# A change to a kernel

A Trainium2 kernel in Tile. Each change is traced through the code before it is run; then its result is given, and at the end why.

## The inputs

From the reference program:

~~~python
D_MODEL = 1024
BATCH = 1
SEQ = 512
DEPTH = 1
DEC_BATCH = 8
DEC_SEQ = 1
PAST_LEN = 4096
PAGE_SIZE = 128
MIX_WIDTH = D_MODEL
N_HEADS = 8
QK_NOPE = 64
QK_ROPE = 32
V_DIM = 64
MLA_WIDTH = N_HEADS * V_DIM
Q_RANK = D_MODEL // 4
KV_RANK = D_MODEL // 8
CHUNK = 128
N_CG = 8
CG_WIDTH = MIX_WIDTH - MLA_WIDTH
CG_DIM = CG_WIDTH // N_CG
D_FF = 2816
CONV_W = 3
PLE_DIM = 256
ROPE_THETA = 10000.0
EPS = 1e-6
Q_BLOCK = 128
SCALE = (QK_NOPE + QK_ROPE) ** -0.5
OFF_KV = Q_RANK
OFF_KR = Q_RANK + KV_RANK
OFF_U = OFF_KR + QK_ROPE
OFF_V = OFF_U + CG_WIDTH
IN_WIDTH = OFF_V + CG_WIDTH
kernel_name = 'hybrid_mla_chunkmlp_convffn_ple_step'
~~~

The reference program's inputs, by name, type and shape:

~~~text
x_prompt: float32 [1, 512, 1024]
x_sample: float32 [8, 1, 1024]
cache_ckv: float32 [1, 320, 128, 128]
cache_krope: float32 [1, 320, 128, 32]
state_conv: float32 [1, 8, 2, 5632]
page_table: int32 [8, 32]
p_prompt: float32 [1, 1, 512, 256]
p_sample: float32 [1, 8, 1, 256]
attn_norm_w: float32 [1, 1024]
w_in: float32 [1, 1024, 1440]
q_norm_w: float32 [1, 256]
w_uq: float32 [1, 256, 768]
q_nope_norm_w: float32 [1, 64]
q_rope_norm_w: float32 [1, 32]
kv_norm_w: float32 [1, 128]
k_rope_norm_w: float32 [1, 32]
w_uk: float32 [1, 128, 8, 64]
k_nope_norm_w: float32 [1, 64]
w_uv: float32 [1, 128, 8, 64]
w_s: float32 [1, 8, 128, 128]
b_s: float32 [1, 8, 128]
w_o: float32 [1, 1024, 1024]
ffn_norm_w: float32 [1, 1024]
w_ff_in: float32 [1, 1024, 5632]
conv_w: float32 [1, 3, 5632]
conv_b: float32 [1, 5632]
w_ff_out: float32 [1, 2816, 1024]
ple_norm_w: float32 [1, 1024]
w_ple_gate: float32 [1, 1024, 1024]
w_ple_proj: float32 [1, 256, 1024]
ple_post_norm_w: float32 [1, 1024]
~~~

## The kernel

This version passes the check below. Parts that the changes do not touch are left out, as marked.

~~~python
from contextlib import ExitStack
import concourse.bass as bass
import concourse.tile as tile
from concourse import mybir
from concourse._compat import with_exitstack
F32 = mybir.dt.float32
F32R = mybir.dt.float32r
BF16 = mybir.dt.bfloat16
I32 = mybir.dt.int32
U32 = mybir.dt.uint32
AF = mybir.ActivationFunctionType
ALU = mybir.AluOpType
AX = mybir.AxisListType
PSUM = bass.MemoryType.PSUM
D = 1024
T = 512
B = 8
NT = T + B
HT = NT // 2
DN = 64
DR = 32
DQ = DN + DR
R = 128
NPG = 32
NPOOL = 320
PAGE = 128
CGW = 512
NFF = 22
SCALE = float(DQ) ** -0.5
EPS = 1e-6
NCONST = 1389
NEARLY = 685
NEG = -1.0e30
NU = 20
NW = 9
NWR = 3
NG = 10
NAT = 8
KRQ = 4
SGS = (59, 60, 62, 63)
EF = 3
PF = 2
@with_exitstack
def trunk_step(ctx: ExitStack, tc: tile.TileContext, I, O):
    nc = tc.nc
    cp = ctx.enter_context(tc.tile_pool(name="cp", bufs=1))
    up = ctx.enter_context(tc.tile_pool(name="up", bufs=1))
    pmm = ctx.enter_context(tc.tile_pool(name="pmm", bufs=3, space=PSUM))
    pms = ctx.enter_context(tc.tile_pool(name="pms", bufs=2, space=PSUM))
    uid = [0]
    def nm(s):
        uid[0] += 1
        return f"{s}_{uid[0]}"
    def U(dt=F32):
        return up.tile([128, 1040], dt, tag="U", name=nm("u"), bufs=NU)
    def W(dt=F32):
        return up.tile([128, 1024], dt, tag="W", name=nm("w"), bufs=NW)
    def WR(dt=F32):
        return up.tile([128, 1024], dt, tag="WR", name=nm("wr"), bufs=NWR)
    def G(dt=F32):
        return up.tile([128, 520], dt, tag="G", name=nm("g"), bufs=NG)
    def A(dt=F32):
        return up.tile([128, 520], dt, tag="A", name=nm("a"), bufs=NAT)
    def Q(dt=F32):
        return up.tile([128, 512], dt, tag="sq", name=nm("sq"), bufs=3)
    def S(w=16, dt=F32):
        return up.tile([128, w], dt, tag=f"s{w}", name=nm("s"), bufs=10 if w == 16 else 1)
    def const(shape, dt, name):
        return cp.tile(shape, dt, tag=name, name=name)
    def mm():
        return pmm.tile([128, 2, 512], F32, tag="mm", name=nm("mm"))
    def ms():
        return pms.tile([128, 512], F32, tag="ms", name=nm("ms"))
    def u3(t, a, b):
        return t[:, 0:a * b].rearrange("p (a b) -> p a b", a=a)
    def pair(n, dt=F32):
        return [u3(U(dt), 2, NT) for _ in range(n)]
# ... lines 78 to 81 left out
    def take(n):
        off[0] += n
        return cst[:, off[0] - n:off[0]]
# ... lines 85 to 105 left out
    def sub(dl, src, dh, eng="v"):
        return (nc.vector if eng == "v" else nc.gpsimd).tensor_sub(dl, src, dh.bitcast(F32))
    def split(dh, dl, src, scale=None, h="a", l="v"):
        if h == "a":
            if scale is None:
                nc.scalar.copy(dh, src)
            else:
                nc.scalar.activation(dh, src, AF.Copy, scale=scale)
        else:
            nc.vector.tensor_copy(dh, src)
        if scale is None:
            sub(dl, src, dh, l)
        else:
            nc.vector.scalar_tensor_tensor(dl, src, scale, dh.bitcast(F32), op0=ALU.mult, op1=ALU.subtract)
    def mm3(out, lh, ll, rh, rl, start, stop):
        nc.tensor.matmul(out, lh, rh, start=start, stop=False)
        nc.tensor.matmul(out, lh, rl, start=False, stop=False)
        return nc.tensor.matmul(out, ll, rh, start=False, stop=stop)
    def mm_cols(out, lhsT, rhs, start=True, stop=True):
        for q in range(0, 128, 32):
            r = nc.tensor.matmul(out[q:q + 32], lhsT[:, q:q + 32], rhs, start=start, stop=stop, tile_position=(0, q))
        return r
    def newton(out, var, y0, t):
        nc.vector.scalar_tensor_tensor(t, var, -0.5, t, op0=ALU.mult, op1=ALU.mult)
        nc.vector.scalar_tensor_tensor(out, t, 1.5, y0, op0=ALU.add, op1=ALU.mult)
    def rsqrt_big(out, var, y0, t):
        nc.scalar.activation(y0, var, AF.Ln)
        nc.scalar.activation(y0, y0, AF.Exp, scale=-0.5)
        nc.scalar.activation(t, y0, AF.Square)
        newton(out, var, y0, t)
    def rsqrt_small(out, var, y, t):
        nc.vector.tensor_scalar(y.bitcast(I32), var.bitcast(I32), 1, None, op0=ALU.arith_shift_right)
        nc.vector.tensor_scalar(y.bitcast(I32), y.bitcast(I32), -1.0, float(0x5F3759DF), op0=ALU.mult, op1=ALU.add)
        for i in range(3):
            nc.vector.tensor_mul(t, y, y)
            newton(out if i == 2 else y, var, y, t)
# ... lines 142 to 144 left out
    wtiles = []
    def wq_add(src, w, l="v", scale=None, tile_=W, parts=1):
        cuts = [(i * w // parts, (i + 1) * w // parts) for i in range(parts)]
        wunits.append((src, l, scale or [None] * parts, tile_, cuts))
        return len(wunits) - 1
    def wload(i):
        while len(wraw) <= i:
            src, _, _, _, cuts = wunits[len(wraw)]
            wraw.append(WR())
            for a, b in cuts if len(wraw) == 1 else [(0, cuts[-1][1])]:
                nc.sync.dma_start(wraw[-1][:, a:b], src[:, a:b])
    def wget(i, ahead=3):
        while len(wtiles) < min(i + 1 + ahead, len(wunits)):
            n = len(wtiles)
            wload(n)
            _, l, scale, tile_, cuts = wunits[n]
            wh, wl = tile_(F32R), tile_(F32R)
            for (a, b), sc in zip(cuts, scale):
                split(wh[:, a:b], wl[:, a:b], wraw[n][:, a:b], scale=sc, l=l)
            wsrc[n], wraw[n] = wraw[n], None
            wtiles.append((wh, wl))
        return wtiles[i]
    k_qkr = [wq_add(I["w_qkr"][j], 832, tile_=U, parts=1 if j else 2) for j in range(4)]
    k_uq = [wq_add(I["w_uq"][j], 768, scale=[g_q[:, i:i + 1] for i in range(2)], parts=2) for j in range(2)]
    k_u = [wq_add(I["w_u"][m], 1024) for m in range(4)]
    k_v = [wq_add(I["w_v"][j], 1024) for j in range(4)]
    class Norm:
        def __init__(self):
            self.acc = None
        def add(self, src):
            q = G()
            nc.scalar.activation(q, src, AF.Square)
            if self.acc is None:
                self.acc = q
            else:
                nc.vector.tensor_add(self.acc, self.acc, q)
        def finish(self, out):
            var, y0, t = G(), G(), G()
            for b in range(2):
                bs = slice(b * HT, (b + 1) * HT)
                ps = ms()
                nc.tensor.matmul(ps[:, 0:HT], ones, self.acc[:, bs], start=True, stop=True)
                nc.vector.tensor_scalar(var[:, bs], ps[:, 0:HT], 1.0 / D, EPS, op0=ALU.mult, op1=ALU.add)
            rsqrt_big(out, var, y0, t)
    nc.scalar.preload_act_table_set("natural_log_exp_and_others")
    TOK = [(0, 128), (128, 128), (256, 128), (384, 128), (512, 8)]
    ORD = (4, 0, 1, 2, 3)
    ps = ms()
# ... lines 193 to 198 left out
    rstd_b = const([128, NT], F32, "rstd_b")
    rtok = const([128, 5], F32, "rtok")
    nc.gpsimd.memset(rtok, 1.0)
    xs = up.tile([128, 256], F32, tag="ss", name="xs", bufs=2).rearrange("p (k t) -> p k t", k=8)
    ps4 = mm()
# ... lines 204 to 218 left out
    for j in range(4):
        xr.append([A(), A()])
        for i in range(2):
            nc.sync.dma_start(xr[j][i], I["xT"][j][:, i])
# ... lines 223 to 225 left out
    for j in range(4):
        h_, v = pair(2, F32R)
        for i in range(2):
            g = g_at[:, 2 * j + i:2 * j + i + 1]
            nc.scalar.activation(h_[:, i], xr[j][i], AF.Copy, scale=g)
            nc.gpsimd.tensor_scalar(xs[:, 2 * j + i], xr[j][i][:, NT - 32:NT], g, None, op0=ALU.mult)
            nc.vector.scalar_tensor_tensor(v[:, i], xr[j][i], g, h_[:, i].bitcast(F32), op0=ALU.mult, op1=ALU.subtract)
        xh.append(h_)
        xl.append(v)
        wz.append(wget(k_qkr[j], 0))
        for i in range(2):
            n0.add(xr[j][i])
# ... lines 238 to 242 left out
    def u_mm(m):
        wh, wl = wget(k_u[m], 1)
        wh, wl = u3(wh, 8, 128), u3(wl, 8, 128)
        ps = mm()
        for kt in range(8):
            j, i = kt // 2, kt % 2
            for b in range(2):
                bs = slice(b * HT, (b + 1) * HT)
                mm3(ps[:, b, 0:HT], wh[:, kt], wl[:, kt], xh[j][:, i, bs], xl[j][:, i, bs], kt == 0, kt == 7)
        uT[m] = A()
        nc.vector.tensor_mul(u3(uT[m], 2, HT), ps[:, :, 0:HT], u3(rstd_b, 2, HT))
        nc.scalar.activation(uT[m], uT[m], AF.Gelu_apprx_tanh)
    sqs = [S(), S()]
    for ssq in sqs:
# ... lines 257 to 282 left out
    ps = ms()
    for t, (t0, n) in enumerate(TOK):
        nc.tensor.matmul(ps[:n, 2 * t:2 * t + 2], rstd_b[0:1, t0:t0 + n], ones[0:1, 0:2], start=True, stop=True)
    nc.vector.tensor_copy(rtok[:, 0:4], ps[:, 0:8].rearrange("p (t a) -> p t a", a=2)[:, :, 0])
    nc.vector.tensor_copy(rtok[:8, 4:5], ps[:8, 8:9])
    rs3 = S()
    def t3(s):
        return s[:, 0:15].rearrange("p (t i) -> p t i", t=5)
    rtok3 = rtok.unsqueeze(2).to_broadcast([128, 5, 3])
    nc.vector.tensor_mul(t3(rs3), rtok3, inv_n.unsqueeze(1).to_broadcast([128, 5, 3]))
    nc.vector.tensor_mul(t3(rs3), t3(rs3), rtok3)
# ... lines 294 to 304 left out
    ct_h, ct_l = (up.tile([128, NT], F32R, tag="P2", name=nm("ct"), bufs=2) for _ in range(2))
    def rope_tables(dst, g):
        nc.vector.tensor_mul(dst[:, :, 0:32], rope_t[:, :, 0:32], g.unsqueeze(1).to_broadcast([128, 5, 32]))
        nc.vector.tensor_mul(dst[:, :, 32:48], rope_t[:, :, 32:48], g[:, 16:32].unsqueeze(1).to_broadcast([128, 5, 16]))
        nc.vector.tensor_mul(dst[:, :, 48:64], rope_t[:, :, 48:64], g[:, 0:16].unsqueeze(1).to_broadcast([128, 5, 16]))
    def rope(dst, src, cos, sn, a, b, eng=nc.vector):
        eng.tensor_mul(a, src, cos)
        eng.tensor_mul(b[:, :, 0:16], src[:, :, 16:32], sn[:, :, 0:16])
        eng.tensor_mul(b[:, :, 16:32], src[:, :, 0:16], sn[:, :, 16:32])
        eng.tensor_add(dst, a, b)
# ... lines 315 to 317 left out
    kra = G()
    u_mm(0)
    for ts_, ssq in zip(((4, 0, 1), (2, 3)), sqs):
        y0, tt, comb = S(), S(), S()
        lo, hi = (0, 15) if 4 in ts_ else (6, 12)
        nc.vector.tensor_mul(ssq[:, lo:hi], ssq[:, lo:hi], rs3[:, lo:hi])
        nc.vector.tensor_scalar(ssq[:, lo:hi], ssq[:, lo:hi], EPS, None, op0=ALU.add)
        rsqrt_small(comb[:, lo:hi], ssq[:, lo:hi], y0[:, lo:hi], tt[:, lo:hi])
        nc.vector.tensor_mul(t3(comb)[:, lo // 3:hi // 3], t3(comb)[:, lo // 3:hi // 3],
                             rtok[:, lo // 3:hi // 3].unsqueeze(2).to_broadcast([128, (hi - lo) // 3, 3]))
        for t in ts_:
            t0, n = TOK[t]
            k = t * 3
            z = zr[t]
            nc.vector.tensor_scalar(z[:, 0:256], z[:, 0:256], comb[:, k:k + 1], None, op0=ALU.mult)
            nc.vector.scalar_tensor_tensor(ctok[:, t], z[:, 256:384], comb[:, k + 1:k + 2], g_kv, op0=ALU.mult, op1=ALU.mult)
            nc.vector.tensor_scalar(kra[:, t * 32:t * 32 + 32], z[:, 384:416], comb[:, k + 2:k + 3], None, op0=ALU.mult)
            pt_ = ms()
            for i in range(2):
                nc.tensor.transpose(pt_[:, i * 128:i * 128 + n], z[:n, i * 128:(i + 1) * 128], ident[:n, :n])
            nc.tensor.transpose(pt_[:, 256:256 + n], ctok[:n, t], ident[:n, :n])
            q = G(F32R)
            qv = q[:, 0:512].rearrange("p (a i n) -> p a i n", a=2, i=2)[:, :, :, 0:n]
            split(qv[:, 0], qv[:, 1], pt_[:, 0:256].rearrange("p (i n) -> p i n", i=2)[:, :, 0:n])
            nc.vector.tensor_copy(ct[:, t0:t0 + n], pt_[:, 256:256 + n])
            split(ct_h[:, t0:t0 + n], ct_l[:, t0:t0 + n], pt_[:, 256:256 + n])
            qlat[t] = q
    nc.gpsimd.tensor_copy(cnew[:8], ctok[:8, 4])
    w5 = "p (t f) -> p t f"
    rope(krt, kra[:, 0:160].rearrange(w5, t=5), rt_k[:, :, 0:32], rt_k[:, :, 32:64],
         kra[:, 160:320].rearrange(w5, t=5), kra[:, 320:480].rearrange(w5, t=5))
    for nme, src in (("ckv", ctok), ("krope", krt)):
        nc.sync.dma_start(O[nme][0:T].rearrange("(t p) f -> p t f", p=128), src[:, 0:4])
        nc.sync.dma_start(O[nme][T:NT], src[:8, 4])
    wuk32 = G()
    nc.sync.dma_start(wuk32[:, 0:512], I["w_uk"])
    wukq = []
    for s in range(2):
        th, tl = (up.tile([128, 2, 260], F32R, tag="P", name=nm("wuk"), bufs=4) for _ in range(2))
        split(th[:, :, 0:256], tl[:, :, 0:256], u3(wuk32, 2, 256))
        wukq.append((th, tl))
    wuq = [wget(k_uq[j], 0) for j in range(2)]
    def h96(t, n=128):
        return t[:n, 0:768].rearrange("p (h d) -> p h d", d=DQ)
    rt = G()
    rt_q = rt[:, 0:320].rearrange("p (t f) -> p t f", t=5)
    rope_tables(rt_q, g_qr)
    qtok, ktok = {}, {}
    stg = G()
    stat, rsd, yt, yt2 = (stg[:, i * 120:i * 120 + 120].rearrange("p (t k) -> p t k", t=5) for i in range(4))
    nc.gpsimd.memset(stat, 1.0)
    for t in ORD:
        t0, n = TOK[t]
        qtok[t], ktok[t] = U(), U()
        q3, k3 = h96(qtok[t], n), h96(ktok[t], n)
        for hf in range(2):
            wh, wl = wuq[hf]
            pq = ms()
            for i in range(2):
                mm3(pq[:n, 0:384], qlat[t][:, i * 128:i * 128 + n], qlat[t][:, 256 + i * 128:256 + i * 128 + n],
                    u3(wh, 2, 384)[:, i], u3(wl, 2, 384)[:, i], i == 0, i == 1)
            hs = slice(hf * 4, hf * 4 + 4)
            nc.scalar.copy(q3[:, hs], pq[:n, 0:384].rearrange("p (h d) -> p h d", d=DQ))
            sq = Q()
            nc.scalar.activation(sq[:n, 0:384], pq[:n, 0:384], AF.Square)
            s3_ = sq[:n, 0:384].rearrange("p (h d) -> p h d", d=DQ)
            nc.vector.tensor_reduce(stat[:n, t, hf * 4:hf * 4 + 4], s3_[:, :, 0:DN], axis=AX.X, op=ALU.add)
            nc.vector.tensor_reduce(stat[:n, t, 16 + hf * 4:20 + hf * 4], s3_[:, :, DN:DQ], axis=AX.X, op=ALU.add)
        pk = ms()
        for a in range(2):
            mm3(pk[:n, a * 256:a * 256 + 256], ct_h[:, t0:t0 + n], ct_l[:, t0:t0 + n],
                wukq[0][0][:, a, 0:256], wukq[0][1][:, a, 0:256], True, True)
        nc.scalar.copy(k3[:, :, 0:DN], pk[:n].rearrange("p (h d) -> p h d", d=DN))
        sk = Q()
        nc.scalar.activation(sk[:n, 0:512], pk[:n], AF.Square)
        nc.vector.tensor_reduce(stat[:n, t, 8:16], sk[:n, 0:512].rearrange("p (h d) -> p h d", d=DN), axis=AX.X, op=ALU.add)
    u_mm(1)
    nc.vector.tensor_scalar(stat[:, :, 0:16], stat[:, :, 0:16], 1.0 / DN, EPS, op0=ALU.mult, op1=ALU.add)
    nc.vector.tensor_scalar(stat[:, :, 16:24], stat[:, :, 16:24], 1.0 / DR, EPS, op0=ALU.mult, op1=ALU.add)
    rsqrt_small(rsd, stat, yt, yt2)
    for t in ORD:
        n = TOK[t][1]
        eng = nc.gpsimd if t > 1 and t < 4 else nc.vector
        q3, k3 = h96(qtok[t], n), h96(ktok[t], n)
        eng.tensor_mul(k3[:, :, 0:DN], k3[:, :, 0:DN], rsd[:n, t, 8:16].unsqueeze(2).to_broadcast([n, 8, DN]))
        nc.scalar.copy(k3[:, :, DN:DQ], krt[:n, t:t + 1].to_broadcast([n, 8, DR]))
        eng.tensor_mul(q3[:, :, 0:DN], q3[:, :, 0:DN], rsd[:n, t, 0:8].unsqueeze(2).to_broadcast([n, 8, DN]))
        eng.tensor_mul(q3[:, :, DN:DQ], q3[:, :, DN:DQ], rsd[:n, t, 16:24].unsqueeze(2).to_broadcast([n, 8, DR]))
        ab = G()
        rope(q3[:, :, DN:DQ], q3[:, :, DN:DQ], rt_q[:n, t, 0:32].unsqueeze(1).to_broadcast([n, 8, DR]),
             rt_q[:n, t, 32:64].unsqueeze(1).to_broadcast([n, 8, DR]),
             ab[:n, 0:256].rearrange("p (h d) -> p h d", d=DR), ab[:n, 256:512].rearrange("p (h d) -> p h d", d=DR), eng)
    qs_, ks_ = qtok[4], ktok[4]
    qgT = const([96, 8, 8], F32, "qgT")
    snall = const([128, 8, 8], F32, "snall")
    qtil = const([128, 8, 8], F32, "qtil")
    qbd = const([128, 8, 4, 8], F32, "qbd")
    nc.gpsimd.memset(snall, NEG)
    nc.gpsimd.memset(qbd, 0.0)
    wukT = WR()
    nc.sync.dma_start(wukT[0:64, 0:1024], I["w_ukT"])
    def s_queries(after):
        ps = ms()
        with tc.issue_after(after.ins):
            for h in range(8):
                nc.tensor.transpose(ps[:96, h * 8:h * 8 + 8], qs_[:8, h * DQ:(h + 1) * DQ], ident[:8, :8])
        nc.vector.tensor_scalar(qgT.rearrange("p h b -> p (h b)"), ps[:96, 0:64], gq96[:, 0:1], None, op0=ALU.mult)
        for j in range(4):
            nc.scalar.copy(qbd[32 * j:32 * j + 32, :, j, :], qgT[64:96].rearrange("p h b -> p b h"))
        nc.vector.tensor_mul(h96(ks_, 8)[:, :, 0:DN], h96(ks_, 8)[:, :, 0:DN], gqk8[:, 0:1].to_broadcast([8, 8, DN]))
        nc.vector.tensor_mul(qs_[:8, 0:768], qs_[:8, 0:768], ks_[:8, 0:768])
        snew = S()
        nc.vector.tensor_reduce(snew[:8, 0:8], h96(qs_, 8), axis=AX.X, op=ALU.add)
        nc.vector.tensor_scalar(snew[:8, 0:8], snew[:8, 0:8], SCALE, None, op0=ALU.mult)
        nc.vector.tensor_mul(snall[:8], eye8[:, 0].rearrange("p (b h) -> p b h", b=8),
                             snew[:8, 0:8].unsqueeze(1).to_broadcast([8, 8, 8]))
        nc.vector.tensor_add(snall[:8], snall[:8], eye8[:, 1].rearrange("p (b h) -> p b h", b=8))
    def s_folded(after):
        ps = ms()
        with tc.issue_after(after.ins):
            for h in range(8):
                nc.tensor.matmul(ps[:, h * 8:h * 8 + 8], wukT[0:64, h * 128:(h + 1) * 128], qgT[0:64, h], start=True, stop=True)
        nc.vector.tensor_copy(qtil.rearrange("p h b -> p (h b)"), ps[:, 0:64])
    bsb = G()
    for i in range(2):
        nc.sync.dma_start(bsb[64 * i:64 * i + 64, 0:512], I["bs2"][i:i + 1].to_broadcast([64, 512]))
    for m in (2, 3):
        u_mm(m)
    sgr = pair(2)
    vg = {}
    def v_out(t, ps):
        n = TOK[t][1]
        vg[t] = G()
        nc.scalar.activation(vg[t][:n, 0:512], ps, AF.Gelu_apprx_tanh, scale=rtok[:n, t:t + 1])
    def v_mm(t):
        t0, n = TOK[t]
        sl = slice(t0, t0 + n)
        ps = mm()[:n, 0]
        for j in range(4):
            wh, wl = wget(k_v[j], 3 - j)
            for i in range(2):
                last = mm3(ps, xh[j][:, i, sl], xl[j][:, i, sl], u3(wh, 2, 512)[:, i], u3(wl, 2, 512)[:, i],
                           j == 0 and i == 0, j == 3 and i == 1)
        v_out(t, ps)
        return last
    def mix(t, after=None):
        t0, n = TOK[t]
        v = vg[t]
        if t == 3:
            nc.sync.dma_start(O["vp"], v[:, 0:512])
        if t == 4:
            nc.sync.dma_start(O["vs"], v[:8, 0:512])
            mx = G()
            m3 = mx[:8, 0:512].rearrange("p (g d) -> p g d", g=8)
            nc.vector.tensor_mul(m3, v[:8, 0:512].rearrange("p (g d) -> p g d", g=8), ws8[:, 0].unsqueeze(2).to_broadcast([8, 8, 64]))
            nc.vector.tensor_add(m3, m3, ws8[:, 1].unsqueeze(2).to_broadcast([8, 8, 64]))
            ps = ms()
            for gp in range(4):
                with tc.issue_after(after.ins):
                    nc.tensor.transpose(ps[:, gp * 8:gp * 8 + 8], mx[:8, gp * 128:(gp + 1) * 128], ident[:8, :8])
            for gp in range(4):
                nc.vector.tensor_mul(sgr[gp // 2][:, gp % 2, T:NT], ps[:, gp * 8:gp * 8 + 8], uT[gp][:, T:NT])
            return
        vh, vl = Q(F32R), Q(F32R)
        split(vh, vl, v[:, 0:512])
        ps = mm()
        for gp in range(4):
            o = ps[:, gp // 2, (gp % 2) * 256:(gp % 2) * 256 + 256]
            gs = slice(gp * 128, gp * 128 + 128)
            rs = slice(gp * 256, gp * 256 + 256)
            mm3(o, vh[:, gs], vl[:, gs], wsh[:, rs], wsl[:, rs], True, True)
        mt = G()
        mv = u3(mt, 4, 128)
        for i in range(2):
            pr = slice(64 * i, 64 * i + 64)
            for a in range(2):
                nc.vector.tensor_add(mv[pr, 2 * a:2 * a + 2],
                                     ps[pr, a].rearrange("p (g c t) -> p g c t", c=2, t=128)[:, :, i],
                                     u3(bsb, 4, 128)[pr, 2 * a:2 * a + 2])
        for gp in range(4):
            nc.gpsimd.tensor_mul(sgr[gp // 2][:, gp % 2, t0:t0 + n], mv[:, gp], uT[gp][:, t0:t0 + n])
    pts = const([1, 256], I32, "pts")
    nc.sync.dma_start(pts, I["pt"])
    ptq = const([128, 64], I32, "ptq")
    for j in range(4):
        nc.sync.dma_start(
            ptq[32 * j:32 * j + 32], I["pt4"][j:j + 1].to_broadcast([32, 64]))
    idx = const([128, 64], I32, "idx")
    nc.vector.tensor_scalar(idx, ptq, 32.0, pid, op0=ALU.mult, op1=ALU.add)
    page_dma, subs, squares, kmms, exps = [], [], [], [], []
    pages = {}
    def s_load_group(b, g):
        if g == 0:
            sh, sl = wukq[b % 2]
            hf = "p (a h) -> p a h"
            nc.scalar.copy(sh[:, :, 256:260], qtil[:, :, b].rearrange(hf, a=2))
            nc.vector.tensor_sub(sl[:, :, 256:260], qtil[:, :, b].rearrange(hf, a=2), sh[:, :, 256:260].bitcast(F32))
            pages[b] = (WR(), [])
        krT, pg = pages[b]
        with ExitStack() as es:
            if subs:
                es.enter_context(tc.issue_after(subs[-1].ins))
            nc.gpsimd.indirect_dma_start(
                krT[:, g * 128:(g + 1) * 128], None, I["krT"],
                bass.IndirectOffsetOnAxis(ap=idx.bitcast(U32)[:, b * 8 + g:b * 8 + g + 1], axis=0))
        pv = u3(page_tile(b, g), 4, 256)
        pg.append(pv)
        pi = b * NPG + g * 4
        with ExitStack() as es:
            if pi >= 8:
                es.enter_context(tc.issue_after(page_dma[pi - 5].ins))
            _, rs = nc.values_load_multi_w_load_instructions(
                pts[0:1, pi:pi + 4], engines=[mybir.EngineType.SP],
                skip_runtime_bounds_check_because="the page table only holds pages of the pool")
        for j in range(4):
            page_dma.append(nc.sync.dma_start(pv[:, j], I["pages"][bass.ds(rs[j], 1)].rearrange("a p f -> (a p) f")))
    def page_tile(b, g):
        if b == 0 or (b > 1 and g in (1, 4, 7)):
            return W()
        return U()
    def s_load(b):
        for g in range(8):
            s_load_group(b, g)
    identb = const([128, 128], BF16, "identb")
    nc.vector.tensor_copy(identb, ident)
    maskb = const([128, 128], BF16, "maskb")
    nc.vector.tensor_copy(maskb, maskf)
    atr = pair(2)
    pq_ = {}
    def prep_items(hp, after=None):
        qk = [None] * 4
        pq_[hp] = [None, qk]
        def v_step():
            cs = slice(hp * 128, hp * 128 + 128)
            ps = ms()
            for t in range(4):
                ts_ = slice(t * 128, t * 128 + 128)
                nc.tensor.matmul(ps[:, ts_], ct[:, ts_], wuv[:, cs], start=True, stop=True)
            v = G()
            nc.scalar.copy(v[:, 0:512], ps)
            pq_[hp][0] = v
        def t_step(c, w):
            h = 2 * hp + c
            src, sc = ((qtok, gq96), (ktok, None))[w]
            ps = ms()
            with ExitStack() as es:
                if after:
                    es.enter_context(tc.issue_after(after.ins))
                for t in range(4):
                    nc.tensor.transpose(ps[:96, t * 128:(t + 1) * 128], src[t][:, h * DQ:(h + 1) * DQ], ident)
            th, tl = (A(F32R), A(F32R)) if c else (G(F32R), G(F32R))
            split(th[:96, 0:512], tl[:96, 0:512], ps[:96], scale=None if sc is None else sc[:, 0:1])
            qk[2 * c + w] = (th, tl)
        return [lambda: t_step(0, 0), lambda: t_step(0, 1), lambda: t_step(1, 0), lambda: t_step(1, 1), v_step]
    pst = {}
    def pa_score(hp, qb):
        qk = pq_[hp][1]
        nk = (qb + 1) * 128
        qs = slice(qb * 128, qb * 128 + 128)
        pS = mm()
        for c in range(2):
            (qh, ql), (kh, kl) = qk[2 * c], qk[2 * c + 1]
            s = pS[:, c, 0:nk]
            nc.tensor.matmul(s, qh[:96, qs], kh[:96, 0:nk], start=True, stop=False)
            nc.tensor.matmul(s, qh[:96, qs], kl[:96, 0:nk], start=False, stop=False)
            nc.tensor.matmul(s, ql[:96, qs], kh[:96, 0:nk], start=False, stop=False)
            nc.tensor.matmul(s[:, nk - 128:nk], identb, maskb, start=False, stop=True)
        mx, sm = S(), S()
        nc.vector.tensor_reduce(mx[:, 0:2], pS[:, :, 0:nk], axis=AX.X, op=ALU.max, negate=True)
        p3 = u3(WR(), 2, 512)
        for c in range(2):
            nc.scalar.activation(p3[:, c, 0:nk], pS[:, c, 0:nk], AF.Exp, bias=mx[:, c:c + 1], accum_out=sm[:, c:c + 1])
        nc.vector.reciprocal(sm[:, 0:2], sm[:, 0:2])
        for c in range(2):
            nc.vector.tensor_scalar(p3[:, c, 0:nk], p3[:, c, 0:nk], sm[:, c:c + 1], None, op0=ALU.mult)
        pst[hp, qb] = p3
    def pa_t(hp, qb):
        p3 = pst[hp, qb]
        pT = mm()
        for k in range(qb + 1):
            for c in range(2):
                o = (k % 2) * 256 + c * 128
                nc.tensor.transpose(pT[:, k // 2, o:o + 128], p3[:, c, k * 128:(k + 1) * 128], ident)
        pt_ = U()
        nb = (qb + 1) // 2
        if nb:
            nc.scalar.copy(u3(pt_, 2, 512)[:, 0:nb], pT[:, 0:nb])
        if qb % 2 == 0:
            nc.scalar.copy(pt_[:, nb * 512:nb * 512 + 256], pT[:, nb, 0:256])
        pst[hp, qb] = pt_
    def pa_out(hp, qb):
        pt_, v = pst.pop((hp, qb)), pq_[hp][0]
        qs = slice(qb * 128, qb * 128 + 128)
        po = ms()
        for k in range(qb + 1):
            ks = slice(k * 128, k * 128 + 128)
            nc.tensor.matmul(po[:, 0:256], v[:, ks], pt_[:, k * 256:k * 256 + 256], start=(k == 0), stop=(k == qb))
        for c in range(2):
            pr = slice(64 * c, 64 * c + 64)
            nc.scalar.copy(atr[hp // 2][pr, hp % 2, qs], po[pr, c * 128:c * 128 + 128])
# ... lines 618 to 621 left out
    def s_split(n):
        if n >= 64:
            return
        b, g = n // 8, n % 8
        pv = pages[b][1][g]
        if n < 12:
            t = U(F32R)
            ch, cl = t[:, 0:512], t[:, 512:1024]
        else:
            ch, cl = A(F32R)[:, 0:512], A(F32R)[:, 0:512]
        raw = pv[:, :, 0:128]
        (nc.gpsimd.tensor_copy if n % 2 else nc.scalar.copy)(u3(ch, 4, 128), raw)
        subs.append(sub(u3(cl, 4, 128), raw, u3(ch, 4, 128), "g"))
        csp[n] = (ch, cl)
    def s_page(q):
        n, j = q // 4, q % 4
        b, g = n // 8, n % 8
        if j == 0:
            for m in (n + 2, n + 3):
                if m not in csp and (m == n + 2 or m > 12):
                    s_split(m)
            if g == 0:
                ss = up.tile([128, 256], F32, tag="ss", name=nm("ss"), bufs=2)
                raw = up.tile([128, 256], F32, tag="raw", name=nm("raw"), bufs=2)
                sc = up.tile([128, 288], F32, tag="sc", name=nm("sc"), bufs=2)
                nc.gpsimd.memset(sc[:, 264:288], 0.0)
                nc.gpsimd.tensor_copy(sc[:, 256:264], snall[:, b])
                bst[b] = (ss, raw, sc)
        ss, raw, sc = bst[b]
        sh, sl = wukq[b % 2]
        ch, cl = csp[n]
        krT, pg = pages[b]
        if j == 0 and g % KRQ == 0:
            pr = ms()
            for i in range(KRQ):
                with ExitStack() as es:
                    if kmms:
                        es.enter_context(tc.issue_after(kmms[-1].ins))
                    r = mm_cols(pr[:, 32 * i:32 * i + 32], krT[:, (g + i) * 128:(g + i + 1) * 128],
                                qbd[:, b].rearrange("p j h -> p (j h)"))
            f = with_qbd.pop(g * 4, None)
            if f:
                f(r)
            nc.scalar.copy(sc[:, g * 32:(g + KRQ) * 32], pr[:, 0:KRQ * 32])
        c = g * 4 + j
        ps = mm()
        js = slice(j * 128, j * 128 + 128)
        for a in range(2):
            last = mm3(ps[:, a, 0:260], ch[:, js], cl[:, js], sh[:, a], sl[:, a], True, True)
        kmms.append(last)
        sq = Q()
        squares.append(nc.scalar.activation(u3(sq, 2, 256), ps[:, :, 0:256], AF.Square))
        nc.scalar.copy(raw[:, c * 8:c * 8 + 8].rearrange("p (a h) -> p a h", a=2), ps[:, :, 256:260])
        nc.vector.tensor_reduce(ss[:, c * 8:c * 8 + 8], sq.rearrange("p (h d) -> p h d", d=DN), axis=AX.X, op=ALU.add)
        if j == 3:
            csp.pop(n)
            if g == 7:
                pages[b] = (None, pg)
                s_softmax(b)
    def s_softmax(b):
        ss, raw, scp = bst[b]
        sc = scp[:, 0:264]
        s3 = sc.rearrange("p (c h) -> p c h", h=8)
        yt = G()
        y0, t = yt[:, 0:256], yt[:, 256:512]
        m1, m2, psum = S(), S(), S()
        def act(*args, **kw):
            with tc.issue_after(squares[-1].ins):
                exps.append(nc.scalar.activation(*args, **kw))
        bst[b] = (scp, psum)
        hold = {}
        def after_keys(f):
            with tc.issue_after(kmms[-1].ins):
                f()
        def mx_t(after=None):
            hold["t"] = ms()
            with tc.issue_after((after or kmms[-1]).ins):
                nc.tensor.transpose(hold["t"][:8, 0:128], m1[:, 0:8], ident)
        def mx_all():
            nc.vector.tensor_reduce(m2[:8, 0:1], hold["t"][:8, 0:128], axis=AX.X, op=ALU.max)
            nc.vector.tensor_mul(m2[:8, 8:16], ident[:8, 0:8], m2[:8, 0:1].to_broadcast([8, 8]))
        def mx_b():
            after_keys(lambda: nc.tensor.matmul(hold["t"][:, 128:136], ones[:8], m2[:8, 8:16], start=True, stop=True))
        def var():
            nc.gpsimd.tensor_scalar(ss, ss, 1.0 / DN, EPS, op0=ALU.mult, op1=ALU.add)
            act(y0, ss, AF.Ln)
        with_qbd[16] = mx_t
        steps.update({
            3: var,
            4: lambda: act(y0, y0, AF.Exp, scale=-0.5),
            5: lambda: act(t, y0, AF.Square),
            6: lambda: nc.vector.tensor_mul(raw, raw, y0),
            7: lambda: nc.vector.scalar_tensor_tensor(t, ss, -0.5, t, op0=ALU.mult, op1=ALU.mult),
            9: lambda: nc.vector.scalar_tensor_tensor(raw, t, 1.5, raw, op0=ALU.add, op1=ALU.mult),
            10: lambda: nc.vector.tensor_add(sc[:, 0:256], sc[:, 0:256], raw),
            12: lambda: nc.vector.tensor_reduce(m1[:, 0:8], s3.rearrange("p c h -> p h c"), axis=AX.X, op=ALU.max),
            18: mx_all,
            21: mx_b,
            22: lambda: nc.vector.tensor_sub(s3, s3, hold["t"][:, 128:136].unsqueeze(1).to_broadcast([128, 33, 8])),
            24: lambda: act(sc, sc, AF.Exp),
            25: lambda: nc.vector.tensor_reduce(psum[:, 0:8], s3.rearrange("p c h -> p h c"), axis=AX.X, op=ALU.add),
            27: lambda: s_pv(b),
            29: lambda: s_out(b),
        })
    def s_pv(b):
        scp, psum = bst.pop(b)
        pg = pages.pop(b)[1]
        po = ms()
        for c in range(32):
            q = 32 * (c % 4)
            with ExitStack() as es:
                if c == 0:
                    es.enter_context(tc.issue_after(kmms[-1].ins))
                nc.tensor.matmul(po[q:q + 32, 0:128], scp[:, c * 8:c * 8 + 32], pg[c // 4][:, c % 4, 128:256],
                                 start=(c < 4), stop=(c >= 28), tile_position=(0, q))
        bst[b] = (po, psum, scp)
        with_qbd[0] = lambda after: s_fin(b, after)
    def s_out(b):
        po, psum, scp = bst.pop(b)
        ol = Q()[:, 0:128]
        with tc.issue_after(squares[-1].ins):
            nc.scalar.copy(ol, po[:, 0:128])
        bst[b] = (ol, psum, scp)
    def s_fin(b, after):
        ol, psum, scp = bst.pop(b)
        pt_ = ms()
        with tc.issue_after(after.ins):
            mm_cols(pt_[:, 0:8], ol, sel, stop=False)
        mm_cols(pt_[:, 0:8], cnew, scp[:, 256:264], start=False)
        mm_cols(pt_[:, 8:16], ones, psum[:, 0:8])
        rc = S()
        nc.vector.reciprocal(rc[:, 0:8], pt_[:, 8:16])
        nc.vector.tensor_mul(olT[:, :, b], pt_[:, 0:8], rc[:, 0:8])
    cur = [0]
    def split_all(tiles, l):
        hs, ls = [], []
        for v in tiles:
            hs += pair(1, F32R)
            ls += pair(1, F32R)
            split(hs[-1], ls[-1], v, l=l)
        return hs, ls
    def s_pages(k):
        for _ in range(k):
            s_page(cur[0])
            cur[0] += 1
            f = steps.pop((cur[0] - 1) % 32, None)
            if f:
                f()
    v_mm(4)
    wsr = W()
    nc.sync.dma_start(wsr[:, 0:1024], I["wsT"])
    nc.vector.tensor_mul(u3(wsr, 8, 128), u3(wsr, 8, 128), trilT.unsqueeze(1).to_broadcast([128, 8, 128]))
    wsh, wsl = WR(F32R), WR(F32R)
    split(wsh[:, 0:1024], wsl[:, 0:1024], wsr[:, 0:1024])
    v_mm(0)
    v1 = v_mm(1)
    s_queries(v1)
    mix(4, v1)
    mix(0)
    v2 = v_mm(2)
    s_folded(v2)
    mix(1)
    v3 = v_mm(3)
    mix(2)
    tc.keep_in_program_order(nc.scalar.preload_act_table_set("natural_log_exp_and_others"))
    wuv = G()
    nc.sync.dma_start(wuv[:, 0:512], I["w_uv"])
    s_load(0)
    s_split(0)
    s_split(1)
    p0 = prep_items(0, v3)
    for f in p0[:4]:
        f()
    mix(3)
    p0[4]()
    blocks = [(hp, qb) for hp in range(4) for qb in range(4)]
    pa_score(0, 0)
    for i, (hp, qb) in enumerate(blocks):
        if qb == 0 and hp < 3:
            pitems = prep_items(hp + 1)
        items = [] if hp == 3 else [pitems[0:2], pitems[2:4], pitems[4:5], []][qb]
        if i + 1 < 16:
            pa_score(*blocks[i + 1])
        pa_t(hp, qb)
        s_pages(1)
        for it in items[:1]:
            it()
        s_pages(1)
        if i:
            pa_out(*blocks[i - 1])
        for it in items[1:]:
            it()
        if 10 <= i < 14:
            s_load_group(1, i - 10)
    pa_out(*blocks[15])
    THIRDS = [(0, 8), (8, 8), (16, 6)]
    k_o = [wq_add(I["w_o"][i], 1024) for i in range(8)]
    k_fi, k_fo, k_pp = {}, {}, {}
    for th, (f0, nf) in enumerate(THIRDS):
        for f in range(f0, f0 + nf):
            for m in (f, NFF + f):
                k_fi[m] = wq_add(I["w_ffi"][m], 1024)
        for m in range(8):
            if th == 2 and m in (0, PF):
                k_pp[m > 0] = wq_add(I["w_pp"][int(m > 0)], 1024)
            k_fo[th, m] = wq_add(I["w_ffo"][th][m], nf * 128)
    k_pg = [wq_add(I["w_pg"][m], 1024) for m in range(8)]
    sgh, sgl = [], []
    while cur[0] < 256:
        n = cur[0] // 4
        b, g = n // 8, n % 8
        s_pages(4)
        if n + 4 < 16:
            s_load_group((n + 4) // 8, (n + 4) % 8)
        if 16 <= n + 6 < 64:
            s_load_group((n + 6) // 8, (n + 6) % 8)
        if n in SGS:
            i, k = divmod(SGS.index(n), 2)
            if k == 0:
                sgh += pair(1, F32R)
                sgl += pair(1, F32R)
            split(sgh[i][:, k], sgl[i][:, k], sgr[i][:, k], l="g")
        if n == 63:
            wget(k_o[0], 3)
            x = pair(4)
            for j in range(4):
                nc.sync.dma_start(x[j], I["xT"][j])
    def halves(v):
        return v.rearrange("p (b t) -> p b t", b=2)
    def o_half(i, ah, al, last=None):
        with tc.issue_after(exps[-1].ins):
            wh, wl = wget(k_o[i])
        wh, wl = (w.rearrange("p (m k c) -> p m k c", m=2, k=4) for w in (wh, wl))
        for mi in range(2):
            m = 2 * (i % 4) + mi
            ps = mm()
            for kt in range(4):
                for b in range(2):
                    bs = slice(b * HT, (b + 1) * HT)
                    mm3(ps[:, b, 0:HT], wh[:, mi, kt], wl[:, mi, kt], ah[kt // 2][:, kt % 2, bs], al[kt // 2][:, kt % 2, bs],
                        kt == 0, kt == 3)
            xv = x[m // 2][:, m % 2]
            nc.vector.tensor_add(halves(xv), halves(xv), ps[:, :, 0:HT])
            if last:
                last(m, xv)
    with_qbd.pop(0)(kmms[-1])
    steps[16] = with_qbd.pop(16)
    for k in sorted(steps):
        steps[k]()
    with_qbd.pop(0)(kmms[-1])
    ps = ms()
    for gp in range(4):
        nc.tensor.matmul(ps[:, gp * 16:gp * 16 + 16], wuv[:, gp * 128:(gp + 1) * 128],
                         olT[:, 2 * gp:2 * gp + 2].rearrange("p h b -> p (h b)"), start=True, stop=True)
    for i in range(2):
        pr = slice(64 * i, 64 * i + 64)
        for a in range(2):
            src = ps[pr, a * 32:a * 32 + 32].rearrange("p (g h b) -> p g h b", h=2, b=8)[:, :, i]
            nc.vector.tensor_copy(atr[a][pr, :, T:NT], src)
    ath, atl = split_all(atr, "v")
    for i in range(4):
        o_half(i, sgh, sgl)
    def wkt(k, nk):
        return [u3(w, nk, 128) for w in wget(k)]
    def proj_kt(ps, w, acts, kts, nk):
        for kt in kts:
            ah, al = acts(kt)
            for b in range(2):
                bs = slice(b * HT, (b + 1) * HT)
                mm3(ps[b][:, 0:HT], w[0][:, kt], w[1][:, kt], ah[:, bs], al[:, bs], kt == 0, kt == nk - 1)
    def proj(k, acts, nk):
        ps = mm()
        proj_kt((ps[:, 0], ps[:, 1]), wkt(k, nk), acts, range(nk), nk)
        return ps
    def proj_two(ks, acts, nk):
        ps, w = [], []
        for k in ks:
            w.append(wkt(k, nk))
            ps.append(mm())
            proj_kt((ps[-1][:, 0], ps[-1][:, 1]), w[-1], acts, range(nk - 1), nk)
        for p_, w_ in zip(ps, w):
            proj_kt((p_[:, 0], p_[:, 1]), w_, acts, [nk - 1], nk)
        return ps
    def proj_apart(k, acts, nk):
        w = wkt(k, nk)
        ps = [ms(), ms()]
        for b in range(2):
            bs = slice(b * HT, (b + 1) * HT)
            for kt in range(nk):
                ah, al = acts(kt)
                mm3(ps[b][:, 0:HT], w[0][:, kt], w[1][:, kt], ah[:, bs], al[:, bs], kt == 0, kt == nk - 1)
        return ps
    nf_ = Norm()
    hnh, hnl = [], []
    def ff_in(m, xv):
        if m % 2 == 0:
            hnh.extend(pair(1, F32R))
            hnl.extend(pair(1, F32R))
        split(hnh[m // 2][:, m % 2], hnl[m // 2][:, m % 2], xv, scale=g_ff[:, m:m + 1])
        nf_.add(xv)
    for i in range(4, 8):
        o_half(i, ath, atl, ff_in)
    hist = WR()
    nc.sync.dma_start(hist[:, 0:704], I["hist"])
    hb = up.tile([128, 44, 8], F32, tag="P2", name="hb", bufs=2)
    convb = up.tile([128, 44, 10], F32, tag="P2", name="convb", bufs=2)
    h4 = hist[:, 0:704].rearrange("p (m k b) -> p m k b", k=2, b=8)
    nc.sync.dma_start(O["convh"], h4[:, :, 1])
    nc.vector.tensor_mul(hb, h4[:, :, 0], cw[:, :, 0:1].to_broadcast([128, 44, 8]))
    hb2 = G()
    hb2v = hb2[:, 0:352].rearrange("p (m b) -> p m b", b=8)
    nc.vector.tensor_mul(hb2v, h4[:, :, 1], cw[:, :, 1:2].to_broadcast([128, 44, 8]))
    nc.vector.tensor_add(hb, hb, hb2v)
    nc.vector.tensor_add(hb, hb, cw[:, :, 3:4].to_broadcast([128, 44, 8]))
    NA = 4
    abuf = []
    for i in range(NA):
        t = up.tile([128, NT + 2], F32, tag="P", name=nm("abuf"), bufs=4)
        nc.gpsimd.memset(t[:, 0:2], 0.0)
        abuf.append(t)
    acnt = [0]
    def hn(kt):
        return hnh[kt // 2][:, kt % 2], hnl[kt // 2][:, kt % 2]
    def ff_half(m, ps):
        a = abuf[acnt[0] % NA]
        acnt[0] += 1
        nc.vector.tensor_mul(halves(a[:, 2:]), ps[:, :, 0:HT], halves(rstd_b))
        c = A()
        nc.scalar.activation(c[:, 0:T], a[:, 2:T + 2], AF.Identity, scale=cw[:, m, 2:3], bias=cw[:, m, 3:4])
        nc.vector.scalar_tensor_tensor(c[:, 0:T], a[:, 1:T + 1], cw[:, m, 1:2], c[:, 0:T], op0=ALU.mult, op1=ALU.add)
        nc.vector.scalar_tensor_tensor(c[:, 0:T], a[:, 0:T], cw[:, m, 0:1], c[:, 0:T], op0=ALU.mult, op1=ALU.add)
        nc.vector.scalar_tensor_tensor(c[:, T:NT], a[:, T + 2:NT + 2], cw[:, m, 2:3], hb[:, m], op0=ALU.mult, op1=ALU.add)
        nc.scalar.copy(convb[:, m], a[:, T:NT + 2])
        return c
    np_, ne = Norm(), Norm()
    e = []
    def e_mm(m):
        wh, wl = (w[:, 0:1024].rearrange("p (m k c) -> p m k c", m=4, k=2)[:, m % 4] for w in wget(k_pp[m // 4]))
        ps = mm()
        for kt in range(2):
            for b in range(2):
                bs = slice(b * HT, (b + 1) * HT)
                mm3(ps[:, b, 0:HT], wh[:, kt], wl[:, kt], peh[:, kt, bs], pel[:, kt, bs], kt == 0, kt == 1)
        e.append(up.tile([128, NT], F32, tag="P", name=nm("e"), bufs=4) if m < 4 else A())
        nc.scalar.copy(halves(e[m]), ps[:, :, 0:HT])
        ne.add(e[m])
    hph, hpl = [], []
    for th, (f0, nf) in enumerate(THIRDS):
        acth, actl = pair(nf // 2, F32R), pair(nf // 2, F32R)
        for f in range(nf):
            if th == 2 and f == 3:
                peh, pel = pair(2, F32R)
                for i in range(2):
                    pe = A()
                    nc.sync.dma_start(pe, I["peT"][:, i])
                    split(peh[:, i], pel[:, i], pe)
            ks = k_fi[f0 + f], k_fi[NFF + f0 + f]
            pg, pu = proj_two(ks, hn, 8) if f0 + f == 0 else (proj(k, hn, 8) for k in ks)
            if f0 + f == 0:
                nc.scalar.preload_act_table_set("natural_log_exp_and_others")
                nf_.finish(rstd_b)
            g = ff_half(f0 + f, pg)
            u_ = ff_half(NFF + f0 + f, pu)
            nc.scalar.activation(g, g, AF.Silu)
            nc.vector.tensor_mul(g, g, u_)
            split(acth[f // 2][:, f % 2], actl[f // 2][:, f % 2], g)
        if th == 2:
            for m in range(EF):
                e_mm(m)
        def act(kt):
            return acth[kt // 2][:, kt % 2], actl[kt // 2][:, kt % 2]
        first = proj_two([k_fo[th, m] for m in range(2)], act, nf)
        for m in range(8):
# ... lines 995 to 997 left out
            if th == 2:
                if m % 2 == 0:
                    hph += pair(1, F32R)
                    hpl += pair(1, F32R)
                split(hph[m // 2][:, m % 2], hpl[m // 2][:, m % 2], xv, scale=g_pl[:, m:m + 1])
                np_.add(xv)
                if m + EF < 8:
                    e_mm(m + EF)
    nc.sync.dma_start(O["conv"], convb)
    for m in range(8):
        ps = (proj if m < 7 else proj_apart)(k_pg[m], lambda kt: (hph[kt // 2][:, kt % 2], hpl[kt // 2][:, kt % 2]), 8)
        if m == 0:
            nc.scalar.preload_act_table_set("natural_log_exp_and_others")
            np_.finish(rstd_b)
            rse = G()
# ... lines 1013 to 1016 left out
            def part(v):
                return halves(v)[:, b]
# ... lines 1019 to 1024 left out
def _layout(inp):
# ... lines 1026 to 1029 left out
    def tiles(w):
        k, m = w.shape
        return ac(w.reshape(k // 128, 128, m // 128, 128).transpose(2, 1, 0, 3))
    def vec(v):
        return v.reshape(-1, 128).T
# ... lines 1035 to 1045 left out
    def over(r, n=128):
        return np.broadcast_to(np.reshape(r, (1, -1)), (n, np.size(r)))
    def col(v):
        return np.concatenate([v, np.ones(128 - v.size, f)])[:, None]
# ... lines 1050 to 1055 left out
    a["cst"] = np.concatenate(
        [vec(g["ffn_norm_w"][0]), vec(g["ple_norm_w"][0]), vec(g["ple_post_norm_w"][0]),
# ... lines 1058 to 1060 left out
         np.tile(np.eye(32, 8, dtype=f), (4, 1)), np.tile(np.eye(32, 8, -24, dtype=f), (4, 1)), np.triu(np.ones((128, 128), f)),
# ... lines 1062 to 1090 left out
_OUTS = {"yT": (8, 128, NT), "ckv": (NT, R), "krope": (NT, DR), "vp": (128, CGW), "vs": (8, CGW),
         "conv": (128, 44, 10), "convh": (128, 44, 8)}
def kernel(**inputs):
# ... lines 1094 to 1098 left out
    I = {k: nc.dram_tensor(k, v.shape, mybir.dt.from_np(v.dtype), kind="ExternalInput").ap() for k, v in arrays.items()}
    O = {k: nc.dram_tensor("out_" + k, s, F32, kind="ExternalOutput").ap() for k, s in _OUTS.items()}
    I["w_ffo"] = [I["w_ffo0"], I["w_ffo1"], I["w_ffo2"]]
    with tile.TileContext(nc) as tc:
        trunk_step(tc, I, O)
    res = _run(nc, [arrays], core_ids=[0]).results[0]
# ... lines 1105 to 1117 left out
~~~

## The check

Each version is built for the chip and then run in the instruction-level simulator with its race detector on. The run must end, and the outputs must be finite and agree with the reference within bounds. A version can fail by a data race, a semaphore race, a deadlock, NaN or inf, wrong values, a read of memory that it has not written, or a refusal by the build. The simulator fills memory that was never written with NaN and refuses most reads of bytes that still belong to an earlier tile. Tile gives a tile its slot at its first write; tiles of one tag take their slots in the order in which the code first writes them, while other ready work may be reordered; a deadlock over slots is found when the kernel is built. The race detector takes semaphore waits and drains, with what follows from them, as order. Queue order serves between TensorE's matmuls and transposes, except in the row-tile case below; on another engine it does not order a compute instruction's write after an earlier compute instruction's read, whatever the distance. It also counts as data races, when nothing orders them, two engines on one PSUM bank and 32-partition quadrant, reads included; two matmuls from different row tiles of one tiling mode into one bank and quadrant; and two Pool instructions in which different Q7 cores both read or both write the same 16 partitions, the cores being counted from each operand's start partition. A wait on an engine's compute instruction covers its earlier compute instructions. Most reads of SBUF or PSUM bytes last written under another tensor's name are refused, padding included.

## Change 1, to the kernel above

~~~diff
--- before.py
+++ after.py
@@ -445,10 +445,11 @@
         u_mm(m)
     sgr = pair(2)
     vg = {}
+    gelus = []
     def v_out(t, ps):
         n = TOK[t][1]
         vg[t] = G()
-        nc.scalar.activation(vg[t][:n, 0:512], ps, AF.Gelu_apprx_tanh, scale=rtok[:n, t:t + 1])
+        gelus.append(nc.scalar.activation(vg[t][:n, 0:512], ps, AF.Gelu_apprx_tanh, scale=rtok[:n, t:t + 1]))
     def v_mm(t):
         t0, n = TOK[t]
         sl = slice(t0, t0 + n)
@@ -776,24 +777,22 @@
     v_mm(0)
     v1 = v_mm(1)
     s_queries(v1)
-    mix(4, v1)
     mix(0)
     v2 = v_mm(2)
     s_folded(v2)
+    mix(4, v2)
     mix(1)
     v3 = v_mm(3)
     mix(2)
-    tc.keep_in_program_order(nc.scalar.preload_act_table_set("natural_log_exp_and_others"))
+    with tc.issue_after(gelus[-1].ins):
+        tc.keep_in_program_order(nc.scalar.preload_act_table_set("natural_log_exp_and_others"))
     wuv = G()
     nc.sync.dma_start(wuv[:, 0:512], I["w_uv"])
     s_load(0)
     s_split(0)
     s_split(1)
-    p0 = prep_items(0, v3)
-    for f in p0[:4]:
+    for f in prep_items(0, v3):
         f()
-    mix(3)
-    p0[4]()
     blocks = [(hp, qb) for hp in range(4) for qb in range(4)]
     pa_score(0, 0)
     for i, (hp, qb) in enumerate(blocks):
@@ -803,6 +802,8 @@
         if i + 1 < 16:
             pa_score(*blocks[i + 1])
         pa_t(hp, qb)
+        if i == 0:
+            mix(3)
         s_pages(1)
         for it in items[:1]:
             it()
~~~

### Trace

1. The diff, hunk by hunk.
   - `gelus = []`, with `gelus.append(...)` in `v_out`: keeps the handle of the same ScalarE instruction. Same operands, `vg[t]` (tag G) and `ps` (tag mm).
   - `mix(4, v1)` becomes `mix(4, v2)`, placed after `v_mm(2)` and `s_folded(v2)`. Tags G (`mx`) and ms; reads `uT`, writes `sgr` columns T:NT.
   - The table preload is traced inside `tc.issue_after(gelus[-1].ins)`. ScalarE only.
   - `prep_items(0, v3)` loses its handle: all five items run in order, with no `issue_after` on `v3`. Tags ms, G, A.
   - `mix(3)` moves from before `p0[4]()` into loop trip i = 0, after `pa_t(0, 0)`. Tags Q (2), mm (1), G (1); reads `wsh`, `wsl` (WR), `uT` (A), `vg[3]`, `bsb` (G).

2. Gelu handle. `nc.scalar.activation` returns an instruction, as `squares.append(nc.scalar.activation(...))` also uses it. When the preload is traced, `v_mm` has run for 4, 0, 1, 2, 3, so `gelus[-1]` belongs to t = 3. Both instructions are on ScalarE and the edge points backward. `u_mm`'s Gelu calls for m = 0..3 come earlier in the code. No cycle comes from this edge.

3. `mix(4, v2)`. It reads `vg[4]`, written by `v_mm(4)`, and `uT[0..3]`, written by `u_mm`. The transposes go behind `v2`, the last matmul of `v_mm(2)`, already traced. `mx` is G and is released after the transposes. G held around there: `bsb`, `ct`, `vg[4]`, `vg[1]`, `vg[2]`, `mx`, with `vg[0]` and its `mt` perhaps still draining: at most 8 of 10. The ms tile is freed by four multiplies into `sgr`. This closes.

4. Does dropping `v3` leave a hazard in `prep_items`? `if after:` guards the `issue_after`, and `qtok`/`ktok` were finished in the ORD loop, so the data dependences are tracked. Between `prep_items(0, v3)` and the list of five, no operand differs. This closes.

5. G and A with `mix(3)` late. G at `mix(3)`: `bsb`, `ct`, `vg[3]`, `wuv`, four from `t_step(0, *)`, one from `v_step`, then `mt` = 10 of 10. After it, `bsb`, `vg[3]` and `mt` go, leaving 7; the next head's two `t_step(0, *)` add 4, making 11, so the last of them waits until `pa_score(0, 3)` has read the tiles of head pair 0. That wait closes no ring: the kernel before the change has it too. A: `uT` 4 plus `t_step(1, *)` 4 = 8 of 8; the next A tiles are written in trip i = 1, after `mix(3)` has released `uT`. That fits.

6. WR, with `NWR = 3`. Which tiles are held when `pa_score(0, 0)` is reached?
   - `wukT` is last read by `s_folded(v2)`: free.
   - The raw v weights are all loaded through `wget` by the end of `v_mm(4)` and read by their splits: free.
   - `wsh, wsl = WR(F32R), WR(F32R)`: read by `mm3(o, vh[:, gs], vl[:, gs], wsh[:, rs], wsl[:, rs], True, True)` in `mix` for t = 0, 1, 2 and 3. The last reader is `mix(3)`. Two slots.
   - `pages[b] = (WR(), [])` in `s_load_group(0, 0)`: `krT` for b = 0, first written by the indirect DMA of `s_load(0)`. It is read by `mm_cols` in `s_page` at g = 0 and g = 4, that is pages 0 and 16, both after `mix(3)` in the code. One slot.
   All three slots are therefore held.

7. `pa_score(0, 0)` then runs `p3 = u3(WR(), 2, 512)`, whose first write is the Exp activation into `p3[:, c, 0:nk]`. It needs a fourth WR slot. `krT` cannot be the one released: page 16 comes at the 17th `s_page`, in trip i = 8, and blocks until then need many further `p3` tiles. The only other candidates are `wsh` and `wsl`, released by the matmuls of `mix(3)`. Before the change `mix(3)` was traced ahead of `pa_score(0, 0)`, so two slots were free by then.

8. Could the scheduler simply run `mix(3)` early, since its inputs are ready? Its matmuls write `ps = mm()`. First writes of tag mm go in code order, with `bufs=3`:
   - `pS` of `pa_score(0, 0)`: its matmuls can run.
   - `pS` of `pa_score(0, 1)`: its matmuls can run.
   - `pT` of `pa_t(0, 0)`: first written by `nc.tensor.transpose(pT[...], p3[:, c, ...], ident)`.
   - `ps` of `mix(3)`.
   `pT` must be written before `ps` of `mix(3)`. Its transpose reads `p3` of (0, 0), which has no slot and no contents.

9. The mm slots close the ring a second way. `pS(0, 0)` is released only after its Exp, which writes `p3(0, 0)`. `pS(0, 1)` is released only after its own Exp, into another WR tile further back. With the third slot meant for `pT`, `ps` of `mix(3)` would be a fourth mm tile and needs one of these released.

10. The cycle in full: Exp into `p3(0, 0)` waits for a WR slot; that slot waits for the `mix(3)` matmuls reading `wsh`/`wsl`; these wait for their mm tile, which comes after `pT(0, 0)`; `pT` waits for the transpose of `p3(0, 0)`, hence for the Exp. No edge depends on timing, and any further WR tile in omitted code could only take slots.

11. Remaining place: Q in `mix(3)` uses `vh`, `vl`, two of three; `sq` of `s_page(0)` comes later. Nothing more there. PSUM pairs on one bank in `mix` keep their shape, and Tile orders accesses of different engines to a bank.

12. Weighing. The preload edge, the later `mix(4)` and the G, A and Q counts close. The late `mix(3)` keeps two of three WR slots while `p3` and `krT` need two more, and the order of tag mm prevents it from running ahead. The forecast is a deadlock over slots, found when the kernel is built, before any value is computed.

Verdict before the run: it deadlocks (chance of passing: 3 in 100).

### Result

The version deadlocked.

~~~text
DeadlockException: Deadlock detected!
Tile sc_586_3316 (needed by I-3317, InstMemset from kernel.py::648) is waiting for a slot of tag 'sc' of pool 'up' (bufs=2); all of that tag's slots are held by sc_252_1571, sc_482_2659.
Tile abuf_1274_7669 (needed by I-7670, InstMemset from kernel.py::941) is waiting for a slot of tag 'P' of pool 'up' (bufs=4); all of that tag's slots are held by wuk_100_569, wuk_101_570, wuk_98_565, wuk_99_566.
Tile wr_238_1510 (needed by I-1511, InstActivation from kernel.py::590) is waiting for a slot of tag 'WR' of pool 'up' (bufs=3); all of that tag's slots are held by wr_182_1073, wr_183_1074, wr_210_1312.
Tile ms_272_1668 (needed by I-1669, InstMatmult from kernel.py::568) is waiting for a slot of tag 'ms' of pool 'pms' (bufs=2); all of that tag's slots are held by ms_256_1603, ms_261_1623.
If the tiles on a line above must be live at the same time, raise bufs= for their tag or give some of them another tag.
  line 1103, in kernel: with tile.TileContext(nc) as tc:
~~~

## Trying a fix

Steps 6 to 10 found it. wr_238_1510 is the first p3, needed by InstActivation I-1511, its Exp at line 590; the held tiles wr_182_1073 and wr_183_1074 are wsh and wsl, wr_210_1312 is krT. The sc, P and ms lines queue behind it.

~~~diff
--- before.py
+++ after.py
@@ -773,5 +773,5 @@
     nc.sync.dma_start(wsr[:, 0:1024], I["wsT"])
     nc.vector.tensor_mul(u3(wsr, 8, 128), u3(wsr, 8, 128), trilT.unsqueeze(1).to_broadcast([128, 8, 128]))
-    wsh, wsl = WR(F32R), WR(F32R)
+    wsh, wsl = U(F32R), U(F32R)
     split(wsh[:, 0:1024], wsl[:, 0:1024], wsr[:, 0:1024])
     v_mm(0)
~~~

With wsh and wsl in tag U, only krT keeps a WR slot, so two p3 tiles fit before the late mix(3). U first holds 8 of xh/xl, 10 of qtok/ktok and these 2, exactly 20; s_queries then frees 2 for sgr. At trip 0 the count is about 15 once v_mm(3) ends. A left-out U tile could delay sgr, but v_mm(3) does not need sgr and frees 8. The G and A counts remain tight; a pass is likely. Chance of passing: 85 in 100.

The patched version passed the check.

The pass confirms that moving `wsh` and `wsl` out of tag WR cures the fault with the late `mix(3)` and the rest of the change kept; the patched version was not run on a chip. The price is two U slots, held until `mix(3)` ends. The forecast's remark on a left-out U tile was a guess, which the pass leaves open. Another place is `NWR = 4`, if SBUF has room, which the printed lines do not show.

## Why change 1 failed

The deciding rule is that a tile's slot comes free only after its last reader, while first writes within a tag keep code order. The second half comes from the check's statement on slots; the first half follows because Tile releases a tile only after all of its accesses. The message does not list mm as full; the ordering rule closes that side. Before the change, `mix(3)` stood ahead of `pa_score(0, 0)`, so its matmuls could free two WR slots without waiting for any `p3`.

On a chip. The build stops while the instructions are being ordered, so no program exists and nothing reaches a chip.

The trace in hindsight. Steps 6 to 10 decided it: step 6 finds the three WR holders, and step 8 supplies the mm order that stops `mix(3)` from running early. Recounted: page 16 falls in trip i = 8 at two pages a trip, G with `ct` reaches 10 of 10 at `mix(3)` and the next head then asks for an eleventh, which waits until `pa_score(0, 3)` has read the tiles of head pair 0, and A reaches 8 of 8. Steps 1 and 4 contain a false statement: the diff does not drop the handle, since the new line is still `for f in prep_items(0, v3):`, so the transposes of the four `t_step` items keep their `issue_after` on `v3`. Step 4's finding of no hazard stands, and the ring does not depend on it.

The runs leave open the second closure in step 9, a fourth mm tile, which the ring does not need. The patched version passed with `mix(3)` at its late place, which agrees with the finding of step 5 that G and A close no ring. Step 10's remark on WR tiles in omitted code rested on left-out lines; the printed holders include no such tile.

To carry over. When a block that is the last reader of long-lived tiles moves later, count that tag's holders at each new tile written before it. Then check whether any tile that the block must write, in PSUM or SBUF, comes behind, in its tag's order, a tile that depends on the waiting one.
